# A change to a kernel

A Trainium2 kernel in raw Bass. Each change is traced through the code before it is run; then its result is given, and at the end why.

## The inputs

From the reference program:

~~~python
D_MODEL = 1024
BATCH = 1
SEQ = 256
DEPTH = 1
CHUNK = 64
RWKV_HEAD_DIM = 64
RWKV_WIDTH = D_MODEL
RWKV_HEADS = RWKV_WIDTH // RWKV_HEAD_DIM
CONV_WIDTH = D_MODEL
CONV_KERNEL = 31
DECAY_LORA = D_MODEL // 16
A_LORA = D_MODEL // 16
V_LORA = D_MODEL // 32
G_LORA = D_MODEL // 8
D_FF = -(-8 * D_MODEL // (3 * 256)) * 256
N_IN_COLS = 3 * RWKV_WIDTH + 2 * CONV_WIDTH + 2 * D_MODEL
RMS_EPS = 1e-6
LN_EPS = 1e-5
GN_EPS = 64e-5
DEPTH_2 = 2
N_MIXERS = 2
N_SSD = (DEPTH_2 + 1) // 2
N_FOX = DEPTH_2 // 2
EPS = 1e-6
SSD_EXPAND = 2
SSD_D_INNER = SSD_EXPAND * D_MODEL
SSD_HEAD_DIM = 64
SSD_HEADS = SSD_D_INNER // SSD_HEAD_DIM
SSD_GROUPS = 4
SSD_HPG = SSD_HEADS // SSD_GROUPS
SSD_STATE = 128
SSD_CONV = 4
SSD_CHUNK = 128
SSD_CONV_DIM = SSD_D_INNER + 2 * SSD_GROUPS * SSD_STATE
SSD_IN_DIM = SSD_D_INNER + SSD_CONV_DIM + SSD_HEADS
FOX_HEAD_DIM = 64
FOX_HEADS = D_MODEL // FOX_HEAD_DIM
FOX_D = FOX_HEADS * FOX_HEAD_DIM
FOX_IN_DIM = 4 * FOX_D + FOX_HEADS
def setup_inputs(seed=0):
    out = dict(first_inputs(seed))
    for name, value in second_inputs(seed + 1).items():
        if name != "x":
            out[name + "_2"] = value
    return out
def setup_inputs(seed=0):
    import zlib
    import numpy as np
    out = dict(_drawn_inputs(seed))
    spreads = {}
    factors = {'decay_w1': 4.08,
     'decay_w2': 4.126,
     'k_k': 2.744,
     'gn_b': 8.0,
     'conv_b': 4.208,
     'conv_ln_b': 8.0,
     'mix_norm_g_2': 6.533,
     'ffn_norm_g_2': 8.0,
     'ssd_conv_b_2': 7.052,
     'ssd_d_2': 145.309,
     'ssd_norm_g_2': 8.0,
     'fox_b_f_2': 12.407,
     'fox_q_norm_g_2': 88.845,
     'fox_k_norm_g_2': 34.262,
     'ffn_conv_b_2': 8.0,
     'final_norm_g_2': 22.673}
    for name, (base, spread) in spreads.items():
        noise = np.random.default_rng([zlib.crc32(name.encode()), seed]).standard_normal(out[name].shape)
        drawn = base * np.exp(spread * noise) if base else spread * noise
        out[name] = __import__('jax').numpy.asarray(drawn.astype(out[name].dtype))
    for name, factor in factors.items():
        out[name] = (out[name] * factor).astype(out[name].dtype)
    return out
~~~

## The kernel

This version passes the check below. Parts that the changes do not touch are left out, as marked.

~~~python
from contextlib import ExitStack
import concourse.bass as bass
from concourse import mybir
F32 = mybir.dt.float32
F32R = mybir.dt.float32r
ALU = mybir.AluOpType
ACT = mybir.ActivationFunctionType
AX_X = mybir.AxisListType.X
P = 128
T = 256
D = 1024
KC = D // P
FF = 2816
FC = FF // P
UNIT_COLS = 512
M_PER_UNIT = UNIT_COLS // P
LOOKAHEAD = 3
EXP_MINUS_HALF = 0.6065306597126334
RMS_EPS, LN_EPS, GN_EPS = 1e-6, 1e-5, 64e-5
RWKV_HEADS, HEAD = 16, 64
# ... lines 21 to 23 left out
SSD_INNER, SSD_HEADS, SSD_GROUPS, SSD_TAPS = 2048, 32, 4, 4
SSD_Z, SSD_XBC = SSD_INNER // P, (SSD_INNER + 2 * SSD_GROUPS * P) // P
# ... lines 26 to 29 left out
    def __init__(self, name, sources, nkc, k_split=1, dmas=(1, 1)):
        self.name, self.sources, self.nkc, self.k_split, self.dmas = name, sources, nkc, k_split, dmas
# ... lines 32 to 48 left out
def build(nc, a, out):
    ctx = ExitStack()
    with ctx:
        sems = {}
        def sem(name):
            if name not in sems:
                sems[name] = ctx.enter_context(nc.semaphore(name))
            return sems[name]
        def sb(name, shape, dt=F32):
            return ctx.enter_context(nc.sbuf_tensor(name, shape, dt))
        raw = [sb(f"raw{i}", [P, KC, UNIT_COLS]) for i in range(2)]
# ... lines 60 to 66 left out
        sub = sb("sub", [P, 12, T])
        arena_base = nc.sbuf_base
        pj = sb("pj", [P, 96, T])
        ident = sb("ident", [P, P])
        ones = sb("ones", [P, P])
# ... lines 72 to 78 left out
        rstd = sb("rstd", [P, T])
        small = sb("small", [SSD_HEADS, T])
        bonus = small[0:RWKV_HEADS, :]
        chunk_decay = sb("chunk_decay", [P, KC, NCHUNK])
        heads_col = sb("heads_col", [SSD_HEADS, 4])
        fox_g = sb("fox_g", [P, 4])
        keep = sb("keep", [P, 4 * KC])
        d_skip = sb("d_skip", [P, SSD_Z])
        d_rows = sb("d_rows", [P, SSD_HEADS])
# ... lines 88 to 147 left out
        z_t, xbc, y_ssd = pj[:, 0:16, :], pj[:, 16:40, :], pj[:, 40:56, :]
        x_gain = pj[:, 40:48, :]
        xdt = pj[:, 56:72, :].rearrange("p a b -> p (a b)").rearrange("p (c f) -> p c f", c=2)
        x_hi_plain = nc.alloc_sbuf_tensor_at("x_hi_plain", [P, KC * T], F32, offset=x_hi_base)
        x_lo_plain = nc.alloc_sbuf_tensor_at("x_lo_plain", [P, KC * T], F32, offset=x_hi_base + KC * T * 4)
        xdt_end = x_lo_plain[:, :]
        NATT, FIRST_UNITS = 6, 4
        att = [pj[:, t:t + 2, :].rearrange("p a b -> p (a b)").rearrange("p (h l) -> p h l", l=P) for t in (80, 82, 72, 74, 76, 78)]
        cbm = pj[:, 84:88, :].rearrange("p a b -> p (a b)").rearrange("p (c g l) -> p c g l", c=2, g=SSD_GROUPS)
        st_ssd = pj[:, 88:96, :].rearrange("p a b -> p (a b)")
        conv_in = [sub[:, i, :] for i in range(4)]
# ... lines 159 to 165 stand in the diff
        q_t, k_t, v_t, gate_t = (pj[:, 8 * i:8 * i + 8, :] for i in range(4))
        o_fox = v_t
        fox_tmp = pj[:, 32:40, :]
        o_tok = [pj[:, 32 + 2 * i:34 + 2 * i, :].rearrange("p a b -> p (a b)") for i in range(2)]
        key_bias = [pj[:, 40:48, :].rearrange("p a b -> p (a b)").rearrange("p (h k) -> p h k", k=P),
                    pj[:, 80:96, :]]
        v_tok = pj[:, 48:56, :].rearrange("p a b -> p (a b)").rearrange("p (c f) -> p c f", c=2)
        NS, FOX_UNITS, O_GROUP = 4, 16, 4
# ... lines 174 to 177 left out
        def fox_unit(i):
            q, r = divmod(i, O_GROUP)
            first = 2 * O_GROUP * (q // 2) + 4 * (r // 2) + r % 2
            return q % 2, (first, first + 2), 2 * O_GROUP * q + first % (2 * O_GROUP)
        pj4 = pj[:, :, :].rearrange("p (s k) t -> p s k t", k=KC)
        y_tok = pj[:, 0:8, :].rearrange("p a b -> p (a b)").rearrange("p (c d) -> p c d", c=2)
        cum_neg = dt_z
        pb = [ctx.enter_context(nc.psum_tensor(f"pb{i}", [P, 512], F32)) for i in range(8)]
        def u_rows(c, r):
            v = uv[c % 2][CHUNK:2 * CHUNK, :].rearrange("p (m r h v) -> p r m h v", m=2, r=4, h=2)
# ... lines 188 to 194 stand in the diff
        halves = (slice(0, HALF), slice(HALF, UNIT_COLS))
        def cols(ap, first):
            v = ap.rearrange("(k p) n -> p k n", p=P)
            return lambda u: [(c, v[:, :, bass.ds(first + UNIT_COLS * u + c.start, HALF)]) for c in halves]
        def gate_up(g, up):
            parts = [w.rearrange("(k p) n -> p k n", p=P) for w in (g, up)]
            return lambda u: [(c, v[:, :, bass.ds(HALF * u, HALF)]) for c, v in zip(halves, parts)]
        def k_split(ap, nkc, parts):
# ... lines 203 to 211 left out
        L = {}
        order = []
        def layer(name, sources, nkc, **kw):
            L[name] = Layer(name, sources, nkc, **kw)
            order.append(L[name])
        def lora_in(u):
# ... lines 218 to 225 stand in the diff
        layer("ug", cols(w_in, 3 * D), [KC] * 4)
        layer("z", cols(w_in, 5 * D), [KC] * 4)
        layer("conv_out", cols(a["w_conv_out"][0], 0), [KC] * 2)
        layer("rwkv_out", cols(a["w_rwkv_out"][0], 0), [KC] * 2)
        layer("w_out", cols(a["w_out"][0], 0), [KC] * 2)
        layer("up0", gate_up(a["ffn_w_gate"][0], a["ffn_w_up"][0]), [KC] * 11)
# ... lines 232 to 238 stand in the diff
        layer("fox_qk", cols(a["fox_w_in_2"][0], 0), [KC] * 4)
        layer("fox_v", cols(a["fox_w_in_2"][0], 2 * D), [KC] * 2)
        layer("fox_g", cols(a["fox_w_in_2"][0], 3 * D), [KC] * 2)
# ... lines 242 to 248 stand in the diff
        for ly in order:
            ly.u0, ly.item0, ly.evac0 = unit, item, evac
            ly.landed, ly.free = ([], []), ([], [])
            for u in range(len(ly)):
                s = unit % 2
                for half in range(2):
# ... lines 255 to 269 stand in the diff
            pairs = (n - lead - 2) // 2 if n >= 6 and ly.k_split == 1 else 0
            for u in range(lead if pairs else 0):
                body(u, u % 2, False)
            if pairs:
                with eng.Fori(lead // 2, lead // 2 + pairs) as i:
                    for p in range(2):
                        body(2 * i + p, p, False)
            for u in range(lead + 2 * pairs if pairs else 0, n):
                body(u, u % 2, u == n - 1)
# ... lines 279 to 286 left out
        def pe_layer(pe, ly, hi, lo, in_ready, in_base, hook=None, after_two=None, halfway=None, high_first=False):
            def body(u, p, last):
                part = u % ly.k_split if isinstance(u, int) else 0
                k0, nk = (ly.first_k(u), ly.nkc[u]) if isinstance(u, int) else (0, KC)
                first, final = part == 0, part == ly.k_split - 1
                group = u // ly.k_split if isinstance(u, int) else u
                done = 0
                if halfway and isinstance(u, int) and u == 0:
# ... lines 295 to 297 left out
                    for k in range(nk):
# ... lines 299 to 301 left out
                        for m in range(done):
                            if k == 0:
                                pe.wait_ge(sem("w_lo_ready"), ly.item0 + m + 1)
# ... lines 305 to 310 left out
                if high_first and isinstance(u, int) and u == 0:
                    done = LOOKAHEAD
                    for m in range(done):
                        pe.wait_ge(sem("evac_done"), ly.evac0 + m + 1)
                        pe.wait_ge(sem("w_lo_ready"), ly.item0 + m + 1)
# ... lines 316 to 327 left out
                for m in range(done, M_PER_UNIT):
                    pe.wait_ge(sem("w_lo_ready"), ly.item0 + M_PER_UNIT * u + m + 1)
# ... lines 330 to 344 left out
        def act_head(act, ly, u, p, m):
            s = (ly.u0 + p) % 2
            nk = ly.nkc[u] if isinstance(u, int) else KC
            if m % (M_PER_UNIT // 2) == 0:
                half = m // (M_PER_UNIT // 2)
                act.wait_ge(sem(f"landed{s}{half}"), nth(ly, u, p, ly.landed[half]))
            if ly.name == "lora_in" and m == 2:
                act.wait_ge(sem("lora_steps"), 5)
            act.wait_ge(sem("block_done"), ly.item0 + M_PER_UNIT * u + m + 1)
            act.activation(w_hi[m][:, 0:nk, :], raw[s][:, 0:nk, m * P:(m + 1) * P], ACT.Copy).then_inc(sem("w_hi_ready"), 1)
        def dve_rest(dve, ly, u, p, m):
# ... lines 356 to 358 left out
            dve.tensor_tensor(w_lo[m][:, 0:nk, :], raw[s][:, 0:nk, m * P:(m + 1) * P], w_hi[m][:, 0:nk, :].bitcast(F32),
                              ALU.subtract).then_inc(sem("w_lo_ready"), 1)
# ... lines 361 to 370 left out
        def act_layer(act, ly, hook=None, lead=0, nxt=None, begin=None):
            def body(u, p, last):
                for m in range(M_PER_UNIT):
                    split_next(act_head, act, ly, nxt, u, p, m, last)
                    if begin and isinstance(u, int) and u + m == 0:
                        begin()
# ... lines 377 to 383 stand in the diff
                    if not rest_last or at_first:
                        split_next(dve_rest, dve, ly, nxt, u, p, m, last)
                    if at_first:
                        begin()
                    if not isinstance(u, int) or u % ly.k_split == ly.k_split - 1:
                        dve.wait_ge(sem("block_done"), ly.item0 + M_PER_UNIT * u + m + 1 + BANKS)
                        out_block(u // ly.k_split if isinstance(u, int) else u, m)
                    if rest_last and not at_first:
# ... lines 392 to 398 stand in the diff
        def tile(base, i):
            return pj[:, base + i, :]
        class Chain:
            def __init__(self, eng, name):
                self.eng, self.sem, self.n = eng, sem(name), 0
            def go(self, ins):
                ins.then_inc(self.sem, 1)
                self.n += 1
            def sync(self):
                self.eng.wait_ge(self.sem, self.n)
            def link(self, ins):
                self.go(ins)
                self.sync()
# ... lines 412 to 422 left out
        def load_params(eng, tiles, signal, share=slice(None)):
            for t, p0, m, src in list(param_pieces(tiles))[share]:
                eng.dma_start(par_tok[p0:p0 + m, t, :], src).then_inc(sem(signal), 16)
# ... lines 426 to 432 left out
        def _(sp):
            sp.dma_start(x_tok, a["x"][0].rearrange("(c p) d -> p c d", p=P)).then_inc(sem("x_loaded"), 16)
            load_params(sp, range(1), "par_first", slice(0, PAR_SHARE))
            for ly in order:
                s0 = ly.u0 % 2
                def body(u, p, last):
                    s = (ly.u0 + p) % 2
                    nk = ly.nkc[u] if isinstance(u, int) else KC
                    for half in range(2):
                        parts = [x for x in ly.sources(u) if x[0].start // HALF == half]
                        if not parts:
                            continue
                        if not isinstance(u, int):
                            sp.wait_ge(sem("w_lo_ready"), ly.item0 + M_PER_UNIT * (u - 2) + M_PER_UNIT // 2 * (half + 1))
                        elif ly.free[half][u]:
# ... lines 448 to 453 stand in the diff
                if ly.name == "conv_out":
                    for i, name in enumerate(("ssd_dt_bias_2", "ssd_a_log_2")):
                        sp.dma_start(heads_col[:, i:i + 1], a[name][0].rearrange("(h a) -> h a", a=1)).then_inc(sem("small_loaded"), 16)
                    sp.dma_start(heads_col[0:FOX_HEADS, 2:3], a["fox_b_f_2"][0].rearrange("(h a) -> h a", a=1)).then_inc(sem("small_loaded"), 16)
                    for h in range(2):
                        for i, name in enumerate(("fox_q_norm_g_2", "fox_k_norm_g_2")):
                            sp.dma_start(fox_g[64 * h:64 * h + 64, i:i + 1], a[name][0].rearrange("(d a) -> d a", a=1)).then_inc(sem("small_loaded"), 16)
                        sp.dma_start(d_rows[64 * h:64 * h + 64, :], a["ssd_d_2"][0].rearrange("(a h) -> a h", a=1).broadcast_to([64, SSD_HEADS])).then_inc(sem("small_loaded"), 16)
                if ly is order[0]:
# ... lines 463 to 466 left out
                    for i, (n, rows) in enumerate((("decay_w2", slice(0, 64)), ("a_2", slice(64, 128)), ("g_2", slice(0, 128)))):
                        sp.dma_start(w2[rows, D * i:D * i + D], a[n][0]).then_inc(sem("small_loaded"), 16)
                else:
                    units(sp, ly, body)
            for c in range(2):
                sp.wait_ge(sem("y_tok_ready"), 2 * (c + 1))
                sp.dma_start(out[0, c * P:(c + 1) * P, :], y_tok[:, c, :]).then_inc(sem("out_done"), 16)
            sp.wait_ge(sem("out_done"), 32)
        @block.gpsimd
        def _(pool):
# ... lines 477 to 481 left out
            pool.nop().then_inc(sem("const_ready"), 1)
# ... lines 483 to 504 left out
            pool.nop().then_inc(sem("const_ready"), 1)
            def add_squares(n):
                def add(i, j):
# ... lines 508 to 512 left out
                pool.tensor_tensor(sub[:, 0, :], sub[:, 0, :], sub[:, 1, :], ALU.add).then_inc(sem("sq_added"), 1)
# ... lines 514 to 516 left out
            pool.dma_start(sub_in, lab_t).then_inc(sem("sub_dma"), 16)
            pool.wait_ge(sem("sub_dma"), 16)
            pool.wait_ge(sem("mixed"), 3 * KC)
            pool.dma_start(lt, sub_in.rearrange("s y t -> y s t")).then_inc(sem("sub_dma"), 16)
            pool.wait_ge(sem("dve_stages"), INVERSES_MADE)
            link(pool.memset(state, 0.0))
            pool.nop().then_inc(sem("pool_stages"), 1)
# ... lines 524 to 527 left out
            def silu_tiles(ly, n):
                def body(u, p, last):
                    for m in range(2):
                        pool.wait_ge(sem("glu_silu_raw"), FC * n + 2 * u + m + 1)
                        pool.tensor_tensor(s_tile[m], s_tile[m], rstd[:, :], ALU.mult).then_inc(sem("glu_silu"), 1)
                units(pool, ly, body)
            add_squares(1)
            silu_tiles(L["up0"], 0)
            add_squares(2)
            ACS_OUT = 48
            def decay_piece(i):
                c, hq = divmod(i, 8)
                src = acs_dram[c].rearrange("(a h) l -> a (h l)", a=1)[:, 4 * P * hq:4 * P * hq + 4 * P]
                if i >= 2:
# ... lines 542 to 572 stand in the diff
                pool.nop().then_inc(sem("key_bias_ready"), 1)
            add_squares(5)
            silu_tiles(L["up2"], 2)
        @block.scalar
        def _(act):
            ch = Chain(act, "act_chain")
            go, sync, link = ch.go, ch.sync, ch.link
            load_params(act, range(1), "par_first", slice(PAR_SHARE, None))
            def log_exp():
                act.preload_act_table_set("natural_log_exp_and_others")
            def norm_in(n, between=None):
# ... lines 584 to 586 left out
                for k in range(KC):
                    act.wait_ge(sem("x_ready"), KC * n + k + 1)
                    act.activation(x_hi[:, k, :], x_res[:, k, :], ACT.Copy, scale=par_col(name, o + k)).then_inc(sem("x_hi_ready"), 1)
                    if n and k:
                        act.activation(sub[:, k - 1, :], x_res[:, k - 1, :], ACT.Square).then_inc(sem("sq_ready"), 1)
                if between:
                    between()
                for k in range(KC - 1 if n else 0, KC):
                    act.activation(sub[:, k, :], x_res[:, k, :], ACT.Square).then_inc(sem("sq_ready"), 1)
                if n in (0, 4, 5):
                    log_exp()
            def inverse_root(bank):
                link(act.activation(rs[:, :], pb[bank][:, 0:T], ACT.Ln, bias=eps[:, 0:1], scale=1.0 / D))
                act.activation(rstd[:, :], rs[:, :], ACT.Exp, scale=-0.5).then_inc(sem("rstd_ready"), 1)
# ... lines 601 to 606 left out
            def mix_keep(i, tiles):
                for k in tiles:
                    first = L["rk"].evac0 + KC * i if i < 2 else L["v"].evac0
                    act.wait_ge(sem("evac_done"), first + k + 1 + BANKS)
                    act.activation(slot((R, K, V)[i])[:, k, :], unmixed[i][:, k, :], ACT.Copy,
                                   scale=keep[:, KC * i + k:KC * i + k + 1]).then_inc(sem("mix_kept"), 1)
# ... lines 613 to 619 left out
            def key_squares(tiles):
                for k in tiles:
                    act.wait_ge(sem("mixed"), KC + k + 1)
                    act.activation(slot(SQ)[:, k, :], slot(K)[:, k, :], ACT.Square, scale=par_col("k_k", k)).then_inc(sem("kk_sq"), 1)
# ... lines 624 to 632 left out
            def lora_evac(f, dst, bias):
                for j in range(4):
# ... lines 635 to 637 left out
                    if bias:
                        go(act.activation(slot(dst)[:, 2 * j, :], bank[:, 0:T], ACT.Sigmoid, bias=par_col(bias, 2 * j)))
                        act.activation(slot(dst)[:, 2 * j + 1, :], bank[:, T:2 * T], ACT.Sigmoid,
                                       bias=par_col(bias, 2 * j + 1)).then_inc(sem("lora_ready"), 1)
                    else:
                        act.activation(slot(dst)[:, 2 * j:2 * j + 2, :], bank[:, :], ACT.Copy).then_inc(sem("lora_ready"), 1)
            def keys(tiles):
                for k in tiles:
                    act.activation(slot(KK)[:, k, :], slot(K)[:, k, :], ACT.Copy, scale=par_col("k_k", k)).then_inc(sem("mix_kept"), 1)
            def v_stages(u, m):
# ... lines 648 to 658 left out
                if i == 3:
                    sync()
                    act.wait_ge(sem("lora_ready"), 8)
                    for k in range(KC):
                        act.activation(rate_tmp[:, k, :], slot(A)[:, k, :], ACT.Identity, scale=par_col("k_a", k),
                                       bias=keep[:, 3 * KC + k:3 * KC + k + 1]).then_inc(sem("mix_kept"), 1)
# ... lines 665 to 769 left out
            def y_heads(u, m):
                if (u, m) == (0, 1):
                    act.wait_ge(sem("pool_stages"), GN_ROOTED)
                    for k in range(KC):
                        act.activation(slot(R)[:, k, :], slot(R)[:, k, :], ACT.Identity, scale=par_col("gn_w", k),
                                       bias=par_col("gn_b", k)).then_inc(sem("gn_root"), 1)
# ... lines 776 to 788 left out
            def branch_squares(i, first, tiles):
                for k in tiles:
                    act.wait_ge(sem("evac_done"), first + k + 1 + BANKS)
                    act.activation(sub[:, k, :], tile(64 if i else 0, k), ACT.Square).then_inc(sem("osq_ready"), 1)
# ... lines 793 to 804 left out
            def ffn(n, up, down, nxt=None, down_hook=None):
                src = g_tile if n == 0 else c_tile
                def sig(u, m):
# ... lines 808 to 811 left out
                    act.activation(s_tile[m], src[m], ACT.Silu).then_inc(sem("glu_silu_raw"), 1)
# ... lines 813 to 817 left out
                def hook(u, m):
# ... lines 819 to 826 left out
            def down0_hook(u, m):
                first = L["down0"].evac0
# ... lines 829 to 844 left out
            def xbc_hook(u, m):
                def tile_of(j):
                    return xbc[:, j, :] if isinstance(j, int) else pj[:, bass.ds(SSD_Z + j, 1), :].rearrange("p a b -> p (a b)")
                j = M_PER_UNIT * u + m
                act.wait_ge(sem("evac_done"), L["ssd_xbc"].evac0 + j + 1 + BANKS)
                act.activation(tile_of(j), conv_in[m], ACT.Identity, scale=par_col("ssd_conv_w_2", (SSD_TAPS - 1) * SSD_XBC + j),
# ... lines 851 to 877 stand in the diff
                    act.wait_ge(sem("yz_sum"), q // 2 - 1)
                act.activation(sub[:, 2 * (q % 4):2 * (q % 4) + 2, :], y_ssd[:, 2 * q:2 * q + 2, :], ACT.Square).then_inc(sem("yz_sq"), 1)
            def roots(groups):
                for g in groups:
                    act.wait_ge(sem("yz_sum"), g + 1)
                    go(act.activation(sub[:, 8 + g, :], pb[4 + g][:, 0:T], ACT.Ln, bias=eps[:, 0:1], scale=1.0 / (4 * P)))
                sync()
                for g in groups:
                    act.activation(sub[:, 8 + g, :], sub[:, 8 + g, :], ACT.Exp, scale=-0.5).then_inc(sem("yz_root"), 1)
            def yz_heads(g):
                for m in range(4 * g, 4 * g + 4):
                    act.wait_ge(sem("yn_ready"), m + 1)
                    act.activation(yz_hi[:, m, :], y_ssd[:, m, :], ACT.Copy).then_inc(sem("yz_hi_ready"), 1)
            for i in range(16):
                c, hq = divmod(i, 8)
                act.wait_ge(sem(f"decay_landed{i % 2}"), 16 * (i // 2 + 1))
                if i == 0:
                    act.wait_ge(sem("heads_ready"), 1)
                for r in range(4):
                    t, h = att[i % NATT][:, r, :], 4 * hq + r
                    go(act.activation(t, t, ACT.Relu, scale=-1.0, bias=tok_heads[:, c, h:h + 1]))
# ... lines 899 to 911 stand in the diff
                if i == 14:
                    roots([0])
            square(5)
            square(6)
            roots([1])
# ... lines 917 to 926 left out
            def head_roots(i, t):
# ... lines 928 to 934 left out
                act.activation(tmp2, tmp2, ACT.Exp, scale=-0.5).then_inc(sem("fox_rms"), 1)
# ... lines 936 to 940 left out
            def q_norm(u, m):
                if (u, m) == (2, 0):
                    head_squares(0, q_t, L["fox_qk"].evac0 + KC)
                if (u, m) == (2, 1):
                    log_exp()
                    act.wait_ge(sem("abs_ready"), 2)
                    link(act.activation(dt_e[0:FOX_HEADS, :], dt_e[0:FOX_HEADS, :], ACT.Exp, scale=-1.0))
                    act.activation(dt_e[0:FOX_HEADS, :], dt_e[0:FOX_HEADS, :], ACT.Ln, bias=1.0).then_inc(sem("log_ready"), 1)
# ... lines 949 to 1008 left out
        def _(dve):
            ch = Chain(dve, "dve_chain")
            go, sync, link = ch.go, ch.sync, ch.link
            stt, tt, ts = dve.scalar_tensor_tensor, dve.tensor_tensor, dve.tensor_scalar
# ... lines 1013 to 1020 left out
            def scaled(dst):
                def out_block(u, m):
# ... lines 1023 to 1151 left out
                        dve.wait_ge(sem("sub_dma"), 32)
# ... lines 1153 to 1308 left out
            def plain(dst):
                def out_block(u, m):
                    dve.tensor_copy(tile(dst, M_PER_UNIT * u + m), pb[m][:, 0:T]).then_inc(sem("evac_done"), 1)
                return out_block
            def post_norm(i, src, name):
                dve.wait_ge(sem("rstd_ready"), RSTD_BRANCH[i])
                n = ch.n
                for k in range(KC + 1):
                    if k < KC:
                        go(stt(tile(src, k), tile(src, k), par_col(name, k), rstd[:, :], ALU.mult, ALU.mult))
                    if k:
                        dve.wait_ge(sem("dve_chain"), n + k)
                        tt(x_res[:, k - 1, :], x_res[:, k - 1, :], tile(src, k - 1), ALU.add).then_inc(sem("x_ready"), 1)
# ... lines 1322 to 1324 left out
            def ffn(n, up, down, out_block, nxt=None):
                w = lambda tap, j: par_col("ffn_conv_w_2", (n - 1) * GLU_TAPS * FC + tap * FC + j)
                def hidden(u, m):
                    if m < 2:
                        tt(g_tile[m], pb[m][:, 0:T], rstd[:, :], ALU.mult).then_inc(sem("evac_done"), 1)
# ... lines 1330 to 1356 left out
            def residual(u, m):
# ... lines 1358 to 1360 left out
                dve.nop().then_inc(sem("evac_done"), 1)
# ... lines 1362 to 1364 left out
            def gain_in(n):
                name, o = NORMS[n]
                for k in range(KC):
                    ts(x_gain[:, k, :], x_res[:, k, :], par_col(name, o + k), None, ALU.mult).then_inc(sem("gain_ready"), 1)
# ... lines 1369 to 1376 left out
            for m in range(M_PER_UNIT):
                dve.nop().then_inc(sem("xbc_conv"), 1)
            def xbc_block(u, m):
                dve.wait_ge(sem("xbc_conv"), M_PER_UNIT * u + m + 1)
                tt(conv_in[m], pb[m][:, 0:T], rstd[:, :], ALU.mult).then_inc(sem("evac_done"), 1)
                if m >= 2:
                    xbc_taps(u, 2 * (m - 2))
            def xbc_taps(u, first):
                for s in range(1, SSD_TAPS):
                    for i in range(2):
                        m = first + i
                        j = M_PER_UNIT * u + m
                        t = xbc_tile(j)
                        if s == 1:
                            dve.wait_ge(sem("xbc_begun"), j + 1)
                        else:
# ... lines 1393 to 1428 stand in the diff
                    stt(y_ssd[:, m, :], y_ssd[:, m, :], par_col("ssd_norm_g_2", m), sub[:, 8 + g, :], ALU.mult, ALU.mult).then_inc(sem("yn_ready"), 1)
            def chunk_states():
                for g in range(SSD_GROUPS):
                    dve.wait_ge(sem("st_done"), g + 1)
# ... lines 1433 to 1439 stand in the diff
            for i in range(17):
                if i == FIRST_UNITS:
                    chunk_states()
                if i >= 8:
                    sync()
                if i < 16:
# ... lines 1446 to 1448 left out
                    tt(t, t, cbm[:, c, hq // 2, :].unsqueeze(1).broadcast_to([P, 4, P]), ALU.mult).then_inc(sem("att_ready"), 1)
                if i >= 1:
                    c, hq = divmod(i - 1, 8)
                    dve.wait_ge(sem("y_done"), i)
                    src = pb[2 + (i - 1) % 2][:, 0:T].rearrange("p (m l) -> p m l", l=P)
# ... lines 1454 to 1460 left out
                    else:
                        yy = y_ssd[:, 2 * hq:2 * hq + 2, :]
                        tt(yy[:, :, P:T], yy[:, :, P:T], src, ALU.add).then_inc(sem("y_out_ssd"), 1)
# ... lines 1464 to 1473 left out
            def yz_rest(g):
                for m in range(4 * g, 4 * g + 4):
                    dve.wait_ge(sem("yz_hi_ready"), m + 1)
                    tt(yz_lo[:, m, :], y_ssd[:, m, :], yz_hi[:, m, :].bitcast(F32), ALU.subtract).then_inc(sem("yz_lo_ready"), 1)
# ... lines 1478 to 1489 left out
            def norm_head(i):
                t, g = ((q_t, fox_g[:, 2:3]), (k_t, fox_g[:, 1:2]))[i]
                dve.wait_ge(sem("fox_rms"), i + 1)
                stt(t, t, g, tmp2, ALU.mult, ALU.mult).then_inc(sem("qk_ready"), 1)
            def qk_hook(u, m):
# ... lines 1495 to 1497 left out
                if (u, m) == (1, 3):
                    dve.wait_ge(sem("narrow_done"), 2)
                    link(tt(dt_z[0:nh, :], pb[4][0:nh, 0:T], rstd[0:nh, :], ALU.mult))
                    link(ts(dt_z[0:nh, :], dt_z[0:nh, :], heads_col[0:nh, 2:3], None, ALU.add))
                    stt(dt_e[0:nh, :], dt_z[0:nh, :], -1.0, dt_z[0:nh, :], ALU.mult, ALU.max).then_inc(sem("abs_ready"), 1)
                if (u, m) == (2, 3):
                    dve.wait_ge(sem("log_ready"), 2)
# ... lines 1505 to 1507 left out
                    ts(cum_neg[0:nh, :], acs[0:nh, :], -1.0, None, ALU.mult).then_inc(sem("cum_fox"), 1)
# ... lines 1509 to 1512 left out
            def v_rows(half):
                for c in range(2):
                    dve.wait_ge(sem("v_fox_turned"), 2 * half + c + 1)
                    dve.tensor_copy(v_tok[:, c, 512 * half:512 * half + 512], pb[6 + c][:, :]).then_inc(sem("v_fox_ready"), 1)
# ... lines 1517 to 1586 left out
        def _(pe):
# ... lines 1588 to 1604 left out
            def turn(o, i):
                n = i.shape[0]
                return pe.transpose(o, i, ident[0:n, 0:n])
# ... lines 1608 to 1630 left out
            def lora_products(f):
                rows, src, mid = lora_rows[f]
                if f == 0:
                    pe.wait_ge(sem("small_loaded"), 16 * 3)
# ... lines 1635 to 1675 left out
                    pe.wait_ge(sem("w_lo_ready"), ly.item0 + j + 1)
# ... lines 1677 to 1807 left out
            pe_layer(pe, L["up0"], x_hi, x_lo, "x_lo_ready", X_BASE[1], after_two=lambda: sum_squares(1), high_first=True)
            pe_layer(pe, L["down0"], act_hi, act_lo, "act_lo_ready", 0)
            post_squares(1)
            def narrow_product(w, n, nth):
                pe.wait_ge(sem("gain_ready"), KC * nth)
                for k in range(KC):
# ... lines 1814 to 1823 stand in the diff
                for g in range(SSD_GROUPS):
                    ins = mm(pb[6 + c][:, P * g:P * g + P], xbc[:, 16 + g, t], xbc[:, 20 + g, t], start=True, stop=True)
                ins.then_inc(sem("cb_done"), 1)
# ... lines 1827 to 1836 stand in the diff
                if i >= 2:
                    pe.wait_ge(sem("xdt_ready"), i - 1)
                for r in range(4):
                    ins = turn(pb[6 + i % 2][:, P * r:P * r + P], xbc[:, 4 * b + r, P * c:P * c + P])
                ins.then_inc(sem("xs_turned"), 1)
            pe.wait_ge(sem("evac_done"), L["ssd_xbc"].evac1 + BANKS)
            def group_squares(g):
                pe.wait_ge(sem("yz_sq"), 2 * (g + 1))
                for m in range(4):
                    ins = mm(pb[4 + g][:, 0:T], ones[:, :], sub[:, 4 * (g % 2) + m, :], start=m == 0, stop=m == 3)
                ins.then_inc(sem("yz_sum"), 1)
# ... lines 1848 to 1860 stand in the diff
                        pe.wait_ge(sem("eab_used"), b - 1)
                    for m in range(4 * b, 4 * b + 4):
                        ins = mm(pb[4 + b % 2][:, P * (m % 4):P * (m % 4) + P], st_ssd[:, P * m:P * m + P], xbc[:, 20 + b, P:T], start=True, stop=True)
                    ins.then_inc(sem("yoff_done"), 1)
            for i in range(17):
                if i >= 1:
# ... lines 1867 to 1875 left out
                    ins.then_inc(sem("y_done"), 1)
# ... lines 1877 to 1886 left out
            def q_sums(u, m):
                if (u, m) == (1, 2):
                    pe.wait_ge(sem("small_loaded"), 16 * 13)
                    narrow_product(fox_w, FOX_HEADS, 2)
                if (u, m) == (2, 2):
                    pe.wait_ge(sem("abs_ready"), 2)
# ... lines 1893 to 1920 left out
            for i in range(FOX_UNITS + 3):
# ... lines 1922 to 1934 left out
                if i % 2 == 0 and i < FOX_UNITS:
                    j = i // 2
                    pe.wait_ge(sem("w_lo_ready"), gates.item0 + j + 1)
# ... lines 1938 to 2000 left out
~~~

## The check

Each version is built for the chip and then run in the instruction-level simulator with its race detector on. The run must end, and the outputs must be finite and agree with the reference within bounds. A version can fail by a data race, a semaphore race, a deadlock, NaN or inf, wrong values, a read of memory that it has not written, or a refusal by the build. The simulator fills memory that was never written with NaN and refuses most reads of bytes that still belong to an earlier tile. The race detector takes semaphore waits and drains, with what follows from them, as order. Queue order serves between TensorE's matmuls and transposes, except in the row-tile case below; on another engine it does not order a compute instruction's write after an earlier compute instruction's read, whatever the distance. It also counts as data races, when nothing orders them, two engines on one PSUM bank and 32-partition quadrant, reads included; two matmuls from different row tiles of one tiling mode into one bank and quadrant; and two Pool instructions in which different Q7 cores both read or both write the same 16 partitions, the cores being counted from each operand's start partition. A wait on an engine's compute instruction covers its earlier compute instructions. Most reads of SBUF or PSUM bytes last written under another tensor's name are refused, padding included.

## Change 1, to the kernel above

~~~diff
--- before.py
+++ after.py
@@ -159,7 +159,9 @@
         dt_z, dt_e, dt, acs = (sub[0:SSD_HEADS, i, :] for i in (8, 9, 10, 11))
         tok_heads = sb("tok_heads", [P, 5, SSD_HEADS])
         da_end = small[:, 0:P]
-        eab = sub[:, 0:8, :].rearrange("p a b -> p (a b)").rearrange("p (m l) -> p m l", l=P)
+        eab = y_ssd[:, :, P:T]
+        dt_w = pj[:, 90, :].rearrange("p (k n) -> p k n", n=SSD_HEADS)
+        acs_exp = small[:, P:T]
         b_tok = x_hi_plain[:, 0:512].rearrange("p (g n) -> p g n", g=SSD_GROUPS)
         yz_hi = nc.alloc_sbuf_tensor_at("yz_hi", [P, SSD_Z, T], F32R, offset=arena_base + 56 * T * 4)
         yz_lo = nc.alloc_sbuf_tensor_at("yz_lo", [P, SSD_Z, T], F32R, offset=arena_base + 16 * T * 4)
@@ -188,7 +190,7 @@
             return v[:, r].rearrange("p m h v -> p m (h v)")
         def u_out(r):
             return pb[4][quarter[r], 0:T].rearrange("p (m n) -> p m n", m=2)
-        acs_dram = nc.dram_tensor("acs_dram", [2, SSD_HEADS, P], F32, kind="Internal").ap()
+        acs_dram = nc.dram_tensor("acs_dram", [3, SSD_HEADS, P], F32, kind="Internal").ap()
         sub_in = nc.dram_tensor("sub_in", [CHUNK, P, CHUNK], F32, kind="Internal").ap()
         cum_dram = nc.dram_tensor("cum_dram", [FOX_HEADS, T], F32, kind="Internal").ap()
         HALF = UNIT_COLS // 2
@@ -218,8 +220,6 @@
             return [(slice(0, 64), a["decay_w1"][0].rearrange("(k p) n -> p k n", p=P)),
                     (slice(64, 128), a["a_1"][0].rearrange("(k p) n -> p k n", p=P)),
                     (slice(128, 256), a["g_1"][0].rearrange("(k p) n -> p k n", p=P))]
-        def narrow(ap, first, n):
-            return lambda u: [(slice(0, n), ap.rearrange("(k p) n -> p k n", p=P)[:, :, first:first + n])]
         layer("rk", cols(w_in, 0), [KC] * 4)
         layer("lora_in", lora_in, [KC], dmas=(3, 0))
         layer("v", cols(w_in, 2 * D), [KC] * 2)
@@ -232,7 +232,6 @@
         layer("down0", k_split(a["ffn_w_down"][0], down_kc, 3), down_kc * 2, k_split=3)
         layer("ssd_z", cols(a["ssd_w_in_2"][0], 0), [KC] * 4)
         layer("ssd_xbc", cols(a["ssd_w_in_2"][0], SSD_INNER), [KC] * 6)
-        layer("ssd_dt", narrow(a["ssd_w_in_2"][0], 5120, SSD_HEADS), [KC], dmas=(1, 0))
         layer("ssd_out", k_split(a["ssd_w_out_2"][0], [8, 8], 2), [8, 8] * 2, k_split=2)
         layer("up1", gate_up(up2[0][:, 0:FF], up2[0][:, FF:2 * FF]), [KC] * 11)
         layer("down1", k_split(down2[0], down_kc, 3), down_kc * 2, k_split=3)
@@ -242,7 +241,6 @@
         layer("fox_out", cols(a["fox_w_out_2"][0], 0), [KC] * 2)
         layer("up2", gate_up(up2[1][:, 0:FF], up2[1][:, FF:2 * FF]), [KC] * 11)
         layer("down2", k_split(down2[1], down_kc, 3), down_kc * 2, k_split=3)
-        special = {"ssd_dt": ("narrow_done", 1)}
         landed = [[0, 0], [0, 0]]
         unit, item, evac = 0, 0, 0
         occupant = [[None, None], [None, None]]
@@ -255,15 +253,11 @@
                     landed[s][half] += 16 * ly.dmas[half]
                     ly.landed[half].append(landed[s][half])
                     ly.free[half].append(occupant[s][half])
-                    if ly.name in special:
-                        occupant[s][half] = special[ly.name]
-                    else:
-                        occupant[s][half] = ("w_lo_ready", item + M_PER_UNIT // 2 * (half + 1))
+                    occupant[s][half] = ("w_lo_ready", item + M_PER_UNIT // 2 * (half + 1))
                 unit += 1
-                if ly.name not in special:
-                    item += M_PER_UNIT
-                    if u % ly.k_split == ly.k_split - 1:
-                        evac += M_PER_UNIT
+                item += M_PER_UNIT
+                if u % ly.k_split == ly.k_split - 1:
+                    evac += M_PER_UNIT
             ly.item1, ly.evac1 = item, evac
         def units(eng, ly, body, lead=0):
             n = len(ly)
@@ -377,7 +371,7 @@
                     if hook:
                         hook(u, m)
             units(act, ly, body, 2 if begin else lead)
-        def dve_layer(dve, ly, out_block, hook=None, rest_last=False, nxt=None, begin=None):
+        def dve_layer(dve, ly, out_block, hook=None, rest_last=False, nxt=None, begin=None, lead=0):
             def body(u, p, last):
                 for m in range(M_PER_UNIT):
                     at_first = begin and isinstance(u, int) and u + m == 0
@@ -392,7 +386,7 @@
                         split_next(dve_rest, dve, ly, nxt, u, p, m, last)
                     if hook:
                         hook(u, m)
-            units(dve, ly, body, 2 if begin else 0)
+            units(dve, ly, body, 2 if begin else lead)
         def par_col(name, i):
             c = col[name]
             return par[:, c + i:c + i + 1] if isinstance(i, int) else par[:, bass.ds(c + i, 1)]
@@ -448,6 +442,9 @@
                             sp.wait_ge(sem(ly.free[half][u][0]), ly.free[half][u][1])
                         for c, src in parts:
                             sp.dma_start(raw[s][:, 0:nk, c], src).then_inc(sem(f"landed{s}{half}"), 16)
+                if ly.name == "down0":
+                    sp.wait_ge(sem("w_lo_ready"), L["up0"].item1)
+                    sp.dma_start(dt_w, a["ssd_w_in_2"][0].rearrange("(k p) n -> p k n", p=P)[:, :, 5120:5120 + SSD_HEADS]).then_inc(sem("dt_w_loaded"), 16)
                 if ly.name == "down1":
                     sp.wait_ge(sem("w_lo_ready"), L["up1"].item1)
                     sp.dma_start(fox_w, a["fox_w_in_2"][0].rearrange("(k p) n -> p k n", p=P)[:, :, 4 * D:4 * D + FOX_HEADS]).then_inc(sem("small_loaded"), 16)
@@ -542,31 +539,28 @@
                     pool.wait_ge(sem(f"decay_landed{i % 2}"), 16 * (i // 2))
                 pool.dma_start(att[i % NATT].rearrange("p h l -> p (h l)"), src.broadcast_to([P, 4 * P])).then_inc(sem(f"decay_landed{i % 2}"), 16)
             pool.wait_ge(sem("acs_ready"), 2)
-            pool.dma_start(acs_dram.rearrange("c h l -> h c l"), acs.rearrange("h (c l) -> h c l", c=2)).then_inc(sem("sub_dma"), 16)
+            pool.dma_start(acs_dram[0:2].rearrange("c h l -> h c l"), acs.rearrange("h (c l) -> h c l", c=2)).then_inc(sem("sub_dma"), 16)
             pool.wait_ge(sem("sub_dma"), ACS_OUT)
-            for i in range(FIRST_UNITS):
+            for i in range(NATT):
                 decay_piece(i)
-            pool.wait_ge(sem("xbc_ready"), SSD_XBC)
+            pool.wait_ge(sem("da_ready"), 1)
+            pool.dma_start(acs_dram[2], acs_exp).then_inc(sem("sub_dma"), 16)
+            pool.wait_ge(sem("sub_dma"), ACS_OUT + 16)
             for h in range(2):
-                src = acs_dram[1].rearrange("(a m t) l -> t a m l", a=1, t=2)[h]
+                src = acs_dram[2].rearrange("(a m t) l -> t a m l", a=1, t=2)[h]
                 pool.dma_start(eab[64 * h:64 * h + 64, :, :], src.broadcast_to([64, SSD_Z, P])).then_inc(sem("sub_dma"), 16)
-            pool.wait_ge(sem("xdt_ready"), 4)
-            pool.tensor_tensor(xdt_end.rearrange("p (h d) -> p h d", d=HEAD),
-                               xdt[:, 0, :].rearrange("p (h d) -> p h d", d=HEAD),
-                               tok_heads[:, 4, :].unsqueeze(2).broadcast_to([P, SSD_HEADS, HEAD]), ALU.mult).then_inc(sem("xdt_end_ready"), 1)
-            for i in range(FIRST_UNITS, 16):
-                if i >= NATT:
-                    pool.wait_ge(sem("y_done"), i - NATT + 1)
+            for i in range(NATT, 16):
+                pool.wait_ge(sem("y_done"), i - NATT + 1)
                 decay_piece(i)
             add_squares(3)
             silu_tiles(L["up1"], 1)
             add_squares(4)
             pool.wait_ge(sem("cum_fox"), 1)
             pool.dma_start(cum_dram, cum_neg[0:FOX_HEADS, :]).then_inc(sem("sub_dma"), 16)
-            pool.wait_ge(sem("sub_dma"), 96)
+            pool.wait_ge(sem("sub_dma"), 112)
             flat = cum_dram.rearrange("(a h) k -> a (h k)", a=1)
             pool.dma_start(key_bias[1].rearrange("p h k -> p (h k)"), flat.broadcast_to([P, FOX_HEADS * T])).then_inc(sem("sub_dma"), 16)
-            pool.wait_ge(sem("sub_dma"), 112)
+            pool.wait_ge(sem("sub_dma"), 128)
             for o, i in ((key_bias[0], key_bias[1][:, :, 0:P]), (key_bias[1][:, :, P:T], key_bias[1][:, :, P:T])):
                 link(pool.affine_select(out=o, in_=i, compare_op=ALU.is_ge, fill=MASKED, base=0,
                                         pattern=[[0, FOX_HEADS], [-1, P]], channel_multiplier=1))
@@ -851,27 +845,27 @@
                                bias=par_col("ssd_conv_b_2", j)).then_inc(sem("xbc_begun"), 1)
                 if m == 1 and (not isinstance(u, int) or u):
                     xbc_sigmoids(u - 1)
+                if isinstance(u, int) and (u, m) == (0, 1):
+                    step_sizes()
+            def step_sizes():
+                log_exp()
+                act.wait_ge(sem("small_loaded"), 16 * 12)
+                go(act.activation(heads_col[:, 3:4], heads_col[:, 1:2], ACT.Exp))
+                act.wait_ge(sem("abs_ready"), 1)
+                link(act.activation(dt_e, dt_e, ACT.Exp, scale=-1.0))
+                act.activation(dt_e, dt_e, ACT.Ln, bias=1.0).then_inc(sem("log_ready"), 1)
+                act.wait_ge(sem("acs_ready"), 2)
+                act.activation(acs_exp, acs[:, P:T], ACT.Exp)
+                act.activation(da_end, acs[:, 0:P], ACT.Exp, scale=-1.0, bias=acs[:, P - 1:P]).then_inc(sem("da_ready"), 1)
             def xbc_sigmoids(u):
                 for i in range(M_PER_UNIT):
                     j = M_PER_UNIT * u + i
                     act.wait_ge(sem("xbc_conv"), M_PER_UNIT + j + 1)
                     t = xbc[:, j, :] if isinstance(u, int) else pj[:, bass.ds(M_PER_UNIT * (u + SSD_Z // M_PER_UNIT) + i, 1), :].rearrange("p a b -> p (a b)")
                     act.activation(t, t, ACT.Silu).then_inc(sem("xbc_ready"), 1)
-            act_layer(act, L["ssd_xbc"], xbc_hook, lead=2)
+            act_layer(act, L["ssd_xbc"], xbc_hook, lead=2, nxt=L["ssd_out"])
             xbc_sigmoids(len(L["ssd_xbc"]) - 1)
             log_exp()
-            act.wait_ge(sem("abs_ready"), 1)
-            link(act.activation(dt_e, dt_e, ACT.Exp, scale=-1.0))
-            act.wait_ge(sem("small_loaded"), 16 * 12)
-            go(act.activation(heads_col[:, 3:4], heads_col[:, 1:2], ACT.Exp))
-            act.activation(dt_e, dt_e, ACT.Ln, bias=1.0).then_inc(sem("log_ready"), 1)
-            act.wait_ge(sem("acs_ready"), 2)
-            act.activation(da_end, acs[:, 0:P], ACT.Exp, scale=-1.0, bias=acs[:, P - 1:P]).then_inc(sem("da_ready"), 1)
-            DECAYS_IN = 48 + 32
-            def decay_exps(b):
-                act.wait_ge(sem("sub_dma"), DECAYS_IN)
-                t = eab[:, 4 * b:4 * b + 4, :]
-                act.activation(t, t, ACT.Exp).then_inc(sem("eab_ready"), 1)
             def square(q):
                 act.wait_ge(sem("yz_ready"), q + 1)
                 if q >= 4:
@@ -899,13 +893,7 @@
                 sync()
                 t = att[i % NATT].rearrange("p h l -> p (h l)")
                 act.activation(t, t, ACT.Exp, scale=-1.0).then_inc(sem("att_exp"), 1)
-                if i == FIRST_UNITS - 1:
-                    for b in range(4):
-                        decay_exps(b)
-                if 8 <= i < 8 + LOOKAHEAD:
-                    act_head(act, L["ssd_out"], 0, 0, i - 8)
                 if i == 10:
-                    act.wait_ge(sem("eab_used"), 4)
                     act.wait_ge(sem("evac_done"), L["ssd_z"].evac1 + BANKS)
                 if i >= 11:
                     square(i - 11)
@@ -1393,36 +1381,44 @@
                             dve.wait_ge(sem("xbc_step"), 8 * u + 2 * first + 2 * (s - 2) + i + 1)
                         stt(t[:, s:T], conv_in[m][:, 0:T - s], par_col("ssd_conv_w_2", (SSD_TAPS - 1 - s) * n_xbc + j), t[:, s:T],
                             ALU.mult, ALU.add).then_inc(sem("xbc_conv" if s == SSD_TAPS - 1 else "xbc_step"), 1)
-            dve_layer(dve, ly, xbc_block, rest_last=True)
-            dve.wait_ge(sem("narrow_done"), 1)
-            dve.wait_ge(sem("small_loaded"), 16 * 12)
-            for h in range(2):
-                go(dve.tensor_copy(d_skip[64 * h:64 * h + 64, :], d_rows[64 * h:64 * h + 64, h::2]))
-            link(tt(dt_z, pb[4][0:SSD_HEADS, 0:T], rstd[0:SSD_HEADS, :], ALU.mult))
-            link(ts(dt_z, dt_z, heads_col[:, 0:1], None, ALU.add))
-            stt(dt_e, dt_z, -1.0, dt_z, ALU.mult, ALU.max).then_inc(sem("abs_ready"), 1)
-            dve.wait_ge(sem("log_ready"), 1)
-            link(stt(dt, dt_z, 0.0, dt_e, ALU.max, ALU.add))
-            link(ts(dt_z, dt, heads_col[:, 3:4], -1.0, ALU.mult, ALU.mult))
-            for c in range(2):
-                s = slice(c * P, c * P + P)
-                dve.tensor_tensor_scan(acs[:, s], ones[0:SSD_HEADS, :], dt_z[:, s], 0.0, ALU.mult, ALU.add).then_inc(sem("acs_ready"), 1)
+            def step_sizes(u, m):
+                if not (isinstance(u, int) and (u, m) == (0, 1)):
+                    return
+                dve.wait_ge(sem("narrow_done"), 1)
+                dve.wait_ge(sem("small_loaded"), 16 * 12)
+                for h in range(2):
+                    go(dve.tensor_copy(d_skip[64 * h:64 * h + 64, :], d_rows[64 * h:64 * h + 64, h::2]))
+                link(tt(dt_z, pb[4][0:SSD_HEADS, 0:T], rstd[0:SSD_HEADS, :], ALU.mult))
+                link(ts(dt_z, dt_z, heads_col[:, 0:1], None, ALU.add))
+                stt(dt_e, dt_z, -1.0, dt_z, ALU.mult, ALU.max).then_inc(sem("abs_ready"), 1)
+                dve.wait_ge(sem("log_ready"), 1)
+                link(stt(dt, dt_z, 0.0, dt_e, ALU.max, ALU.add))
+                link(ts(dt_z, dt, heads_col[:, 3:4], -1.0, ALU.mult, ALU.mult))
+                for c in range(2):
+                    s = slice(c * P, c * P + P)
+                    dve.tensor_tensor_scan(acs[:, s], ones[0:SSD_HEADS, :], dt_z[:, s], 0.0, ALU.mult, ALU.add).then_inc(sem("acs_ready"), 1)
+            dve_layer(dve, ly, xbc_block, step_sizes, rest_last=True, lead=2)
+            dve.wait_ge(sem("heads_turned"), 1)
+            flat_heads = tok_heads[:, :, :].rearrange("p a h -> p (a h)")
+            link(dve.tensor_copy(flat_heads, pb[4][:, 0:5 * SSD_HEADS]))
+            dve.nop().then_inc(sem("heads_ready"), 1)
             for c in range(2):
                 dve.wait_ge(sem("cb_done"), c + 1)
                 tt(cbm[:, c], pb[6 + c][:, :].rearrange("p (g l) -> p g l", l=P),
                    tri[:, :].unsqueeze(1).broadcast_to([P, SSD_GROUPS, P]), ALU.mult).then_inc(sem("cbm_ready"), 1)
             dve.wait_ge(sem("b_turned"), 1)
             dve.tensor_copy(b_tok.rearrange("p g n -> p (g n)"), pb[5][:, :]).then_inc(sem("b_tok_ready"), 1)
-            dve.wait_ge(sem("heads_turned"), 1)
-            flat_heads = tok_heads[:, :, :].rearrange("p a h -> p (a h)")
-            link(dve.tensor_copy(flat_heads, pb[4][:, 0:5 * SSD_HEADS]))
-            dve.nop().then_inc(sem("heads_ready"), 1)
             for i in range(8):
                 c, b = divmod(i, 4)
                 dve.wait_ge(sem("xs_turned"), i + 1)
                 tt(xdt[:, c, 512 * b:512 * b + 512].rearrange("p (h d) -> p h d", d=HEAD),
                    pb[6 + i % 2][:, :].rearrange("p (h d) -> p h d", d=HEAD),
                    tok_heads[:, 2 + c, 8 * b:8 * b + 8].unsqueeze(2).broadcast_to([P, 8, HEAD]), ALU.mult).then_inc(sem("xdt_ready"), 1)
+                if i >= 4:
+                    dve.wait_ge(sem("xdt_ready"), b + 1)
+                    tt(xdt_end[:, 512 * b:512 * b + 512].rearrange("p (h d) -> p h d", d=HEAD),
+                       xdt[:, 0, 512 * b:512 * b + 512].rearrange("p (h d) -> p h d", d=HEAD),
+                       tok_heads[:, 4, 8 * b:8 * b + 8].unsqueeze(2).broadcast_to([P, 8, HEAD]), ALU.mult).then_inc(sem("xdt_end_ready"), 1)
             def yz_norm(g):
                 dve.wait_ge(sem("yz_root"), g + 1)
                 for m in range(4 * g, 4 * g + 4):
@@ -1433,7 +1429,7 @@
                     dve.tensor_copy(st_ssd[:, 512 * g:512 * g + 512], pb[6 + g % 2][:, :]).then_inc(sem("st_ready"), 1)
                 for b in range(4):
                     dve.wait_ge(sem("yoff_done"), b + 1)
-                    dve.wait_ge(sem("eab_ready"), b + 1)
+                    dve.wait_ge(sem("sub_dma"), 96)
                     tt(y_ssd[:, 4 * b:4 * b + 4, P:T], pb[4 + b % 2][:, :].rearrange("p (m l) -> p m l", l=P),
                        eab[:, 4 * b:4 * b + 4, :], ALU.mult).then_inc(sem("eab_used"), 1)
                 dve.wait_ge(sem("eab_used"), 4)
@@ -1814,10 +1810,13 @@
                     ins = mm(pb[4][0:n, 0:T], w[:, k, 0:n], x_gain[:, k, :], start=k == 0, stop=k == KC - 1)
                 ins.then_inc(sem("narrow_done"), 1)
             pe_layer(pe, L["ssd_z"], x_hi, x_lo, "x_lo_ready", X_BASE[2], after_two=lambda: sum_squares(2), high_first=True)
+            pe.wait_ge(sem("dt_w_loaded"), 16)
+            narrow_product(dt_w, SSD_HEADS, 1)
             pe_layer(pe, L["ssd_xbc"], x_hi, x_lo, "x_lo_ready", X_BASE[2])
-            s = L["ssd_dt"].u0 % 2
-            pe.wait_ge(sem(f"landed{s}0"), L["ssd_dt"].landed[0][0])
-            narrow_product(raw[s], SSD_HEADS, 1)
+            pe.wait_ge(sem("da_ready"), 1)
+            for i, src in enumerate((acs[:, 0:P], acs[:, P:T], dt[:, 0:P], dt[:, P:T], da_end)):
+                ins = turn(pb[4][:, SSD_HEADS * i:SSD_HEADS * i + SSD_HEADS], src)
+            ins.then_inc(sem("heads_turned"), 1)
             pe.wait_ge(sem("xbc_ready"), SSD_XBC)
             for c in range(2):
                 t = slice(P * c, P * c + P)
@@ -1827,10 +1826,6 @@
             for g in range(SSD_GROUPS):
                 ins = turn(pb[5][:, P * g:P * g + P], xbc[:, 16 + g, 0:P])
             ins.then_inc(sem("b_turned"), 1)
-            pe.wait_ge(sem("da_ready"), 1)
-            for i, src in enumerate((acs[:, 0:P], acs[:, P:T], dt[:, 0:P], dt[:, P:T], da_end)):
-                ins = turn(pb[4][:, SSD_HEADS * i:SSD_HEADS * i + SSD_HEADS], src)
-            ins.then_inc(sem("heads_turned"), 1)
             pe.wait_ge(sem("cbm_ready"), 2)
             for i in range(8):
                 c, b = divmod(i, 4)
@@ -1848,13 +1843,11 @@
             def chunk_states():
                 pe.wait_ge(sem("heads_ready"), 1)
                 pe.wait_ge(sem("b_tok_ready"), 1)
-                pe.wait_ge(sem("xdt_end_ready"), 1)
-                pe.wait_ge(sem("xdt_ready"), 8)
                 for g in range(SSD_GROUPS):
+                    pe.wait_ge(sem("xdt_end_ready"), g + 1)
                     if g >= 2:
                         pe.wait_ge(sem("st_ready"), g - 1)
                     mm(pb[6 + g % 2][:, :], b_tok[:, g, :], xdt_end[:, 512 * g:512 * g + 512], start=True, stop=True).then_inc(sem("st_done"), 1)
-                pe.wait_ge(sem("eab_ready"), 4)
                 for b in range(4):
                     pe.wait_ge(sem("st_ready"), b + 1)
                     if b >= 2:
~~~

### Trace

1. Hunks in order.
- `eab` moves from `sub[:, 0:8]` to `y_ssd[:, :, P:T]`. New are `dt_w = pj[:, 90]` and `acs_exp = small[:, P:T]`.
- `acs_dram` grows from 2 to 3 planes.
- `narrow`, layer `ssd_dt` and `special` go, so item, evac and unit counting becomes uniform.
- `dve_layer` gains `lead`.
- SP loads `dt_w` at `down0` on `dt_w_loaded`.
- Pool issues six decay pieces at once, stores `acs_exp`, loads `eab`, drops its `xdt_end` product and renumbers `sub_dma`.
- ACT moves the step sizes into `ssd_xbc` at (0, 1), adds `nxt=L["ssd_out"]`, and drops `decay_exps`, the heads at i = 8..10 and one `eab_used` wait.
- DVE moves the step sizes likewise, copies the heads first and makes `xdt_end`.
- PE does the narrow product before `ssd_xbc`, turns the heads (pb[4]) right after it, and changes the waits in `chunk_states`.

2. `dt_w`: source [P, 8, 32] is 256 values per partition, exactly one T-wide tile. SP waits for `w_lo_ready >= L["up0"].item1`. Does that block `down0` loads that `up0` needs? With LOOKAHEAD 3 the last `up0` split (unit 10, block 3) falls at (10, 0), and the first `down0` split comes at m = 1, so no cycle. PE waits for 16 on the tensor's own semaphore. The next overwrite printed is `st_ssd` (tiles 88 to 95) by DVE, long after DVE waited for `narrow_done`. Whether down0's operands lie on tile 90 is decided in left-out lines.

3. Narrow product on pb[4]: it waits for `gain_ready` 8. `gain_in` is defined, and the nops stand, before the DVE `ssd_xbc` layer. The old code waited for `narrow_done` immediately after that layer. The call itself is left out, but nothing printed puts it behind the new wait. `x_gain` is tiles 40 to 47, which `xbc` (16 to 39) does not touch. PE's layers use pb[0] to pb[3], so pb[4] stays whole until DVE reads it.

4. Cycle at (0, 1)? ACT runs `split_next`, then its hook. It needs `evac_done` for block 1, which DVE gives in `out_block` before its own hook. DVE's `split_next` needs the w_hi that ACT made before the hook. Then ACT waits for `abs_ready` 1 and DVE supplies it. DVE waits for `log_ready` 1 and ACT supplies it. ACT waits for `acs_ready` 2 and DVE's two scans supply it. DVE first needs `xbc_begun` at m = 2, and ACT gave 1 and 2 already. `small_loaded` 192 comes from 3 + 9 DMAs issued by `conv_out`. No cycle exists.

5. Loop shape: n = 6, lead 2 gives pairs = (6 - 2 - 2) // 2 = 1. Units 0 and 1 are straight, 2 and 3 looped, 4 and 5 straight. So u == 0 is an int on DVE and the hook fires once, with its Chain counts outside the loop. Units 4 and 5 were already ints, so `xbc_block` accepts both kinds.

6. Operands of the step sizes: `sub` rows 8 to 11 do not meet `conv_in` rows 0 to 3. `acs_exp` and `da_end` are disjoint halves of `small`. The `acs_exp` write carries no increment, but the following `da_end` activation increments `da_ready`, and a wait on that covers it. The exponentials are stored [32, 128], matching `acs_dram[2]`.

7. `sub_dma`: 32 after `lt`, 48 after `acs`, 64 after `acs_exp`, 96 after the two `eab` loads. Pool waits for 48 and 64, and DVE for 96. The fox store makes 112 and `key_bias` 128, as the new waits say. The fox store follows `cum_fox`, which DVE raises after its 96 waits, so no other increment can meet them.

8. `eab` bytes: tiles 40 to 55, columns 128 to 255. The DMA follows `da_ready`, hence DVE's `narrow_done` wait, hence PE's reads of `x_gain`. The source view [1, 16, 128] broadcasts to [64, 16, 128]; partition half h takes heads 2m + h, as before. The DVE product writes the same elements it reads. Could the evacuations at i = 1 to 3, before `chunk_states`, write into the P:T half? In the passing code the product overwrites that half without adding, so such a write would already be lost; the chunk-0 lines must stay in columns 0 to 127.

9. Decay pieces now land during `ssd_xbc` in tiles 72 to 83. Tiles 0 to 39 hold z and xbc, 40 to 55 y, 84 to 87 cbm, 88 to 95 the states. Nothing printed for this phase lives in 72 to 83. Piece 6 waits for `y_done` 1 and reuses att[0], correct.

10. Early heads of `ssd_out`: `act_head` waits for landed data and for `block_done` of item0 + m + 1, which is block m of unit 5. At m' = 3 it needs block (5, 2), whose w_lo came at DVE (4, 3). SP reaches `ssd_out` without waiting on the scan phase. The DVE halves remain later and wait on counts.

11. Heads: PE waits for `da_ready`, which covers `acs` and `dt` through ACT's wait on `acs_ready`. DVE's pb[4] read of the narrow result precedes that too. The DVE copy precedes `heads_ready`, which PE awaits before the yoff products in pb[4].

12. `xdt_end`: at i = 4 + b DVE awaits `xdt_ready >= b + 1` and reads the 512 columns written at i = b. Its bytes are `x_lo_plain`, free once PE left `ssd_xbc`. PE reads them under the same name after `xdt_end_ready` g + 1.

13. PE dropped `xdt_ready` 8. State product g = 0 writes pb[6] after `xdt_end_ready` 1, yet DVE reads pb[6] again at i = 6. Can it race? The printed lines hold no call between the definition and `for i in range(17)`, so the call is inside the loop. DVE runs its own at `FIRST_UNITS` = 4, after draining y_done 1 to 3. A matching PE call follows units fed by `att_ready`, which DVE raises only after all eight xdt steps. The PE call line is left out, but this order closes the question if it matches.

14. Dropped ACT `eab_used` wait: squares write `sub` rows 0 to 7, where `eab` no longer lives. The remaining conv_in readers are DVE's taps, before `yz_ready`, and ACT's own reads, ordered by `xbc_begun` to DVE and back by `yz_ready`.

15. Riskiest are the pb[6]/pb[7] reuse, closed by `att_ready` given the call's place, and tile 90 during `down0`, undecided by printed lines. No printed line yields a failure, so a pass is forecast.

Verdict before the run: it passes the check (chance of passing: 82 in 100).

### Result

The version passed the check. It also gave the right result on a Trainium2 chip.

## Why change 1 passed

A near version deadlocked:

~~~text
DeadlockException: Deadlock detected!
simulate(): machine quiescent with 12 timeline(s) still parked — deadlock:
  Core 0: ACT waits for DVE, DVE waits for ACT.
  The program has branches, so an instruction said to be still to come may never run.
  Core 0: ACT is stuck at I-2121 (Activation, kernel.py:855): abs_ready (Sem183) is 0 and must be >= 1. DVE I-6412 (TensorScalarPtr, kernel.py:1498) would add 1, but comes 566 instructions after I-5067, where DVE is stuck.
[cut]
~~~

From that version to this one:

~~~diff
--- before.py
+++ after.py
@@ -372,5 +372,5 @@
                         hook(u, m)
             units(act, ly, body, 2 if begin else lead)
-        def dve_layer(dve, ly, out_block, hook=None, rest_last=False, nxt=None, begin=None):
+        def dve_layer(dve, ly, out_block, hook=None, rest_last=False, nxt=None, begin=None, lead=0):
             def body(u, p, last):
                 for m in range(M_PER_UNIT):
@@ -387,5 +387,5 @@
                     if hook:
                         hook(u, m)
-            units(dve, ly, body, 2 if begin else 0)
+            units(dve, ly, body, 2 if begin else lead)
         def par_col(name, i):
             c = col[name]
@@ -1398,5 +1398,5 @@
                     s = slice(c * P, c * P + P)
                     dve.tensor_tensor_scan(acs[:, s], ones[0:SSD_HEADS, :], dt_z[:, s], 0.0, ALU.mult, ALU.add).then_inc(sem("acs_ready"), 1)
-            dve_layer(dve, ly, xbc_block, step_sizes, rest_last=True)
+            dve_layer(dve, ly, xbc_block, step_sizes, rest_last=True, lead=2)
             dve.wait_ge(sem("heads_turned"), 1)
             flat_heads = tok_heads[:, :, :].rearrange("p a h -> p (a h)")
~~~

The change could most easily have broken where the step sizes became a handshake inside `ssd_xbc`. ACT's `step_sizes()` waits for `abs_ready` 1, which only DVE's hook supplies at this point. That hook returns at once unless `isinstance(u, int) and (u, m) == (0, 1)`.

`units` decides whether u is an int. With n = 6 and `lead=2`, pairs = (6 - 2 - 2) // 2 = 1: units 0 and 1 are straight-line, 2 and 3 looped, 4 and 5 straight-line, so the hook fires. ACT's layer also has `lead=2`.

The near version left DVE at lead 0. There pairs = (6 - 0 - 2) // 2 = 2, so units 0 to 3 run inside `Fori` with a symbolic u, and the hook is skipped at units 4 and 5 as well. DVE never emits the first `abs_ready` increment. The message agrees: ACT is stuck at I-2121 with `abs_ready` 0, and the increment named as still to come, DVE I-6412, lies 566 instructions beyond I-5067. That one is likely the fox increment in `qk_hook`. What DVE waits for at I-5067 is cut; likely it is something ACT gives after its hook.

The deciding rule comes from the code: a hook tested on an int u is skipped in units that run inside `Fori` with a symbolic u. The message confirms it.

The trace in hindsight. Step 5 decided it: it computed the one looped pair and concluded that `u == 0` is an int on DVE, on which step 4's "No cycle exists" depends. 

Step 15 ranked the `pb[6]`/`pb[7]` reuse and tile 90 as riskiest, whereas the near version failed at the peeling. Step 13 guessed the place of PE's `chunk_states` call from left-out lines. Steps 2, 3 and 8 also leaned on left-out lines: `down0`'s operands, the place of `gain_in`'s call, and the chunk-0 evacuation.

The pass settles these doubts for the simulated run. The chip run showed a right result, which does not by itself prove the absence of a race.

To carry over. When a cross-engine handshake moves into a layer hook tested on an integer unit, compute from each engine's `lead` and n which units are peeled from the loop, and check that both sides emit the hook.
